# A change to a kernel

A Trainium2 kernel in raw Bass. Each change is traced through the code before it is run; then its result is given, and at the end why.

## The inputs

From the reference program:

~~~python
D_MODEL = 1024
BATCH = 1
SEQ = 256
DEPTH = 2
CHUNK = 64
EPS = 1e-6
CONV_CH = D_MODEL // 2
CONV_WIDTH = 31
GLA_HEADS = 4
GLA_DK = D_MODEL // 16
GLA_DV = D_MODEL // 8
GLA_GATE_RANK = 16
GLA_GATE_TAU = 16.0
FOX_HEADS = 16
FOX_HD = D_MODEL // FOX_HEADS
Q_BLOCK = 128
PEER_HEADS = 8
PEER_NKEYS = 128
PEER_N = PEER_NKEYS * PEER_NKEYS
PEER_QDIM = 256
PEER_TOPK = 16
PEER_TOKEN_BLOCK = 128
EVEN_IN = 2 * CONV_CH + 2 * GLA_HEADS * GLA_DK + 2 * GLA_HEADS * GLA_DV + GLA_GATE_RANK
ODD_IN = 3 * FOX_HEADS * FOX_HD + FOX_HEADS
DEPTH_2 = 1
N_Q_HEADS = 8
N_KV_HEADS = 2
HEAD_DIM = 64
Q_GROUP = N_Q_HEADS // N_KV_HEADS
ATT_WIDTH = N_Q_HEADS * HEAD_DIM
KV_WIDTH = N_KV_HEADS * HEAD_DIM
WINDOW = 128
ATT_BLOCK = 128
SGU_WIDTH = D_MODEL // 2
SGU_GROUPS = 8
SGU_GROUP_DIM = SGU_WIDTH // SGU_GROUPS
SGU_CHUNK = 128
N_BRANCHES = 2
IN_WIDTH = ATT_WIDTH + 2 * KV_WIDTH + 2 * SGU_WIDTH + N_BRANCHES * D_MODEL
D_FF = 256 * ((8 * D_MODEL // 3 + 255) // 256)
def setup_inputs(seed=0):
    out = dict(first_inputs(seed))
    for name, value in second_inputs(seed + 1).items():
        if name != "x":
            out[name + "_2"] = value
    return out
def setup_inputs(seed=0):
    import zlib
    import numpy as np
    out = dict(_drawn_inputs(seed))
    spreads = {}
    factors = {'ev_conv_ln_b': 4.533,
     'ev_gate_b': 2.918,
     'od_q_norm_g': 4.445,
     'od_k_norm_g': 4.658,
     'ffn_norm': 3.79,
     'q_norm_2': 8.0,
     'k_norm_2': 8.0,
     'sinks_2': 115.264,
     'sgu_norm_2': 5.371,
     'conv_b_2': 4.786,
     'b_s_2': 3.157,
     'ffn_norm_2': 2.836}
    for name, (base, spread) in spreads.items():
        noise = np.random.default_rng([zlib.crc32(name.encode()), seed]).standard_normal(out[name].shape)
        drawn = base * np.exp(spread * noise) if base else spread * noise
        out[name] = jnp.asarray(drawn.astype(out[name].dtype))
    for name, factor in factors.items():
        out[name] = (out[name] * factor).astype(out[name].dtype)
    return out
~~~

## The kernel

This version passes the check below. Parts that the changes do not touch are left out, as marked.

~~~python
from contextlib import ExitStack
import numpy as np
import concourse.bass as bass
from concourse import mybir
F32 = mybir.dt.float32
F32R = mybir.dt.float32r
BF16 = mybir.dt.bfloat16
F16 = mybir.dt.float16
I32 = mybir.dt.int32
U16 = mybir.dt.uint16
U32 = mybir.dt.uint32
ALU = mybir.AluOpType
ACT = mybir.ActivationFunctionType
AX = mybir.AxisListType
P = 128
T = 256
TB = T // P
D = 1024
KC = D // P
# ... lines 20 to 22 left out
RING = 3
BODY = 6
GROUP_T = 8
QUAD = 4
UNITS = 3
PIECE = 1024
# ... lines 29 to 31 left out
CC = CONV_CH // P
GH, DK, DV, CHUNK, RANK, TAU = 4, 64, 128, 64, 16, 16.0
NCH = T // CHUNK
LEVELS = [32, 16, 8, 4, 2, 1]
# ... lines 36 to 44 left out
G_EV, G_PEER0, G_OD, G_PEER1, G_MIX2, G_FFN2 = range(6)
NORMS = 6
def build(nc, a, out):
    ctx = ExitStack()
    with ctx:
# ... lines 50 to 53 left out
        bank = [ctx.enter_context(nc.psum_tensor(f"bank{i}", [P, 512], F32)) for i in range(8)]
        big = sb("big", [P, 128 * T])
        ring = sb("ring", [P, RING, PIECE])
# ... lines 57 to 61 left out
        one = sb("one", [P, 1])
        ones = one[:, :].to_broadcast([P, P])
# ... lines 64 to 66 left out
        gains = sb("gains", [P, NORMS * KC])
# ... lines 68 to 79 left out
        by_token = big[:, 24576:24576 + TB * D]
# ... lines 81 to 92 left out
        def carve(n, size=1):
            at = cursor[0]
            cursor[0] += n
            assert cursor[0] <= 27904, cursor
            return big[:, at:at + n]
        rt, rr = (big[:, 27904 + i * T:27904 + (i + 1) * T] for i in range(2))
        rr_and_tokens, rr_tokens = big[:, 27904 + T:27904 + 2 * T + TB], big[:, 27904 + 2 * T:27904 + 2 * T + TB]
        sq = big[:, 28672:28672 + KC * T]
# ... lines 101 to 104 left out
        xv, sqv = b3(xT[:, :], KC), b3(sq, KC)
# ... lines 106 to 111 stand in the diff
        cw, cb, lng, lnb = ev_small[:, 0:o], ev_small[:, o:o + 4], ev_small[:, o + 4:o + 8], ev_small[:, o + 8:o + 12]
# ... lines 113 to 120 left out
        e_q, e_k, e_r = carve(2 * T), carve(2 * T), carve(4 * T)
        e_v = carve(TB * GH * DV)
        e_glr = carve(T)
        at_zb = cursor[0]
# ... lines 125 to 132 stand in the diff
        e_o, e_osq, e_orr = carve(4 * T), carve(4 * T), carve(4 * T)
        e_y = carve(KC * T)
        e_mask = carve(7 * P).bitcast(I32)
        e_si, e_ti, e_xr = carve(P).bitcast(I32), carve(P).bitcast(I32), carve(2 * P).bitcast(I32)
# ... lines 137 to 182 left out
        f_half = [sco[:, j * T:(j + 1) * T] for j in range(BODY)]
# ... lines 184 to 190 stand in the diff
            key_scored scores_out gate_shifted gate_exped slots_ready slots_turned turned
            quadrupled matched first_hot second_hot gates_spread gated pool_step dve_step act_step
            ev_z_ready ev_z_in ev_z_log ev_o_log ln_log ev_decay_part ev_fade
            ev_expb ev_expk ev_dif ev_difexp ev_qk_level ev_level ev_level_in ev_kdec ev_kdec_turned ev_kdt
            ev_gate ev_r ev_chunk_sums ev_states ev_o ev_o_out ev_o_sq ev_o_sum ev_o_root ev_y
            conv_input conv_step taps_laid conv_mixed ln_sum ln_centred ln_sq ln_var ln_root ln_normed ev_ya
# ... lines 197 to 200 left out
            sgu_mixed sgu_y merged_out merged ff_half ff_in ff_last ff_silu ff_z ff_gated ff_tap""".split()
# ... lines 202 to 210 stand in the diff
                ("od_in_c", "od_in", 11, POOL), ("od_out", "od_out", 8, POOL),
                ("wq1", "wq1", 16, POOL), ("u1", "u1", HALF, POOL), ("u1b", "u1", HALF, DVE),
                ("v1", "v1", HALF, DVE), ("v1b", "v1", HALF, DVE),
# ... lines 214 to 228 stand in the diff
        of_u = [starts[f"u{layer}"] for layer in range(2)]
# ... lines 230 to 242 left out
        def _(sp):
# ... lines 244 to 276 left out
                    load(piece(at + j), k0 + j)
# ... lines 278 to 284 stand in the diff
                    sp.dma_start(o_fb[:, 0:1], a["od_fb"]).then_inc(g["od_tables_loaded"], 16)
                    sp.dma_start(keysb, a["keys1"]).then_inc(g["keys_loaded"], 16)
                if name == "sb_in":
                    sp.wait_ge(g["x_ready"], 4 * 4)
                    sp.dma_start(s_ws, a["sb_ws"]).then_inc(g["sb_tables_loaded"], 16)
                    sp.dma_start(s_bs, a["sb_bs"]).then_inc(g["sb_tables_loaded"], 16)
                    sp.dma_start(s_norm, a["sb_norm"]).then_inc(g["sb_tables_loaded"], 16)
                    sp.dma_start(f_cw, a["ff_cw"]).then_inc(g["sb_tables_loaded"], 16)
                    sp.dma_start(f_cb, a["ff_cb"]).then_inc(g["sb_tables_loaded"], 16)
            for j in range(4):
                sp.wait_ge(g["x_ready"], 4 * 5 + j + 1)
                sp.dma_start(out[:, j * 512:(j + 1) * 512], xT[:, j * 512:(j + 1) * 512]).then_inc(g["stored"], 16)
            sp.wait_ge(g["stored"], 64)
        @block.gpsimd
        def _(pool):
            steps = [0]
            def step(ins):
                steps[0] += 1
                ins.then_inc(g["pool_step"], 1)
            def settle():
                pool.wait_ge(g["pool_step"], steps[0])
# ... lines 306 to 318 left out
            step(pool.memset(b3(e_reset, NCH)[:, :, 0:1], 0.0))
# ... lines 320 to 326 stand in the diff
                count, t0 = 2 * (T // GROUP_T) * layer + m, i * (3 * GROUP_T) + (m % (T // GROUP_T)) * GROUP_T
# ... lines 328 to 330 left out
                for rows, at, n in ((e_rows, 0, 2), (g_parts[:, :], 2, PARTS)):
                    for r in range(n):
                        v = rows[:, r * T:(r + 1) * T][:, bass.ds(t0, GROUP_T)].rearrange("p (t o) -> p t o", o=1)
                        last = pool.tensor_copy(dst[:, at + r], v.to_broadcast([P, GROUP_T, QUAD]))
                last.then_inc(g["quadrupled"], 1)
            def lows(name, first, end):
                k0 = starts[name] + first
                loops = (end - first) // BODY
# ... lines 339 to 355 stand in the diff
                lows(f"u{layer}", 0, HALF)
# ... lines 357 to 380 left out
                else:
# ... lines 382 to 395 left out
                    pool.wait_ge(g["sb_tables_loaded"], 16 * 5)
# ... lines 397 to 402 left out
                    lows("sb_ab", 0, 8)
                    lows("sb_out", 0, 8)
                    lows("up", 0, 4)
        @block.scalar
        def _(act):
            n, u = [0], [0]
            nh = [0]
# ... lines 410 to 421 stand in the diff
                    act.wait_ge(g["pieces_used"], n[0])
                for j in range(4):
                    ready(j)
                    A(xh[:, 2 * j:2 * j + 2, :], b3(src[:, j * 512:(j + 1) * 512], 2), ACT.Copy).then_inc(g["x_hi_done"], 1)
            def raw_norm(k, each, units):
                def square(j):
                    act.wait_ge(g["x_ready"], 4 * (k - 1) + j + 1)
                    A(sq[:, j * 512:(j + 1) * 512], xT[:, j * 512:(j + 1) * 512], ACT.Square).then_inc(g["norm_squared"], 1)
# ... lines 430 to 516 left out
            def lay_taps(count):
                for w in range(laid[0], min(laid[0] + count, CONV_W)):
                    A(tap_diag[w], ident[:, :], ACT.Copy, scale=cw[:, w * CC + CC - 1:w * CC + CC]).then_inc(g["taps_laid"], 1)
                laid[0] += count
            nc.scalar.preload_act_table_set(LN_EXP)
            highs(1)
            act.wait_ge(g["gains_loaded"], 16)
            for j in range(4):
                act.wait_ge(x_quarter[j], 16)
                for c in (2 * j, 2 * j + 1):
                    last = A(xh[:, c, :], xv[:, c, :], ACT.Copy, scale=gains[:, G_EV * KC + c:G_EV * KC + c + 1])
                last.then_inc(g["ev_raw_hi"], 1)
# ... lines 529 to 571 stand in the diff
                act.wait_ge(g["units_out"], 7 + j)
                for b in range(TB):
# ... lines 574 to 584 stand in the diff
            for r in range(2):
                act.wait_ge(g["ev_o"], r + 1)
# ... lines 587 to 593 stand in the diff
            A(e_r, e_r, ACT.Silu).then_inc(g["ev_r"], 1)
            nc.scalar.preload_act_table_set(LN_EXP)
            highs(24)
            def y_high(j):
                A(xh[:, 2 * j:2 * j + 2, :], b3(e_y[:, j * 512:(j + 1) * 512], 2), ACT.Copy).then_inc(g["x_hi_done"], 1)
            act.wait_ge(g["pieces_used"], 21)
# ... lines 600 to 602 left out
            highs(25)
            act.wait_ge(g["ln_centred"], 4)
            A(e_sq2, e_xc, ACT.Square).then_inc(g["ln_sq"], 1)
            highs(26)
# ... lines 607 to 612 stand in the diff
                  scale=lng[:, c:c + 1]).then_inc(g["ev_ya"], 1)
# ... lines 614 to 618 left out
            highs(n[0] + 2)
            def experts(layer):
                raw_norm(1 + 2 * layer, True, 8)
                for s in range(8):
                    act.wait_ge(g["key_scored"], 8 * layer + s + 1)
                    A(sco[:, s * 512:(s + 1) * 512], bank[4 + s % 4][:, :], ACT.Copy).then_inc(g["scores_out"], 1)
# ... lines 625 to 800 left out
            def last_tap(m, i=0):
# ... lines 802 to 806 left out
                for half in range(2):
                    col = m * 2 + half
                    last = A(f_zc[m % 3][:, half * T:(half + 1) * T], b3(f_z[m % 3], 2)[:, half, 2:ZW], ACT.Identity,
                             scale=f_cw[:, bass.ds(i * 18 + (3 * col + 2), 1)], bias=f_cb[:, bass.ds(i * 6 + col, 1)])
# ... lines 811 to 864 left out
        def _(dve):
# ... lines 866 to 868 left out
            def step(ins):
                steps[0] += 1
                ins.then_inc(g["dve_step"], 1)
            def settle():
                dve.wait_ge(g["dve_step"], steps[0])
            xs, ax = [0], [0]
            def low_pair(src, j):
                dve.wait_ge(g["x_hi_done"], 4 * xs[0] + j + 1)
                c = slice(2 * j, 2 * j + 2)
                V.tensor_tensor(xl[:, c, :], b3(src, KC)[:, c, :], xh[:, c, :].bitcast(F32), ALU.subtract).then_inc(g["x_lo_done"], 1)
            def lows_of(src):
                for j in range(4):
# ... lines 881 to 887 stand in the diff
                dve.wait_ge(g["ax_hi"], i * BODY + (ax[0] + k + 1))
                c = (k0 + k) % RING
                V.tensor_tensor(xl[:, c, :], src(k, i), xh[:, c, :].bitcast(F32), ALU.subtract).then_inc(g["ax_lo"], 1)
            def accumulated(name, count, src):
                k0 = starts[name]
                for k in range(RING):
                    low(k0 + k)
# ... lines 895 to 905 left out
            def raw_norm(k, each, work):
                def add(j):
                    dve.wait_ge(g["norm_squared"], 4 * k + j + 1)
                    settle()
                    ins = V.tensor_tensor(sq[:, 0:512], sq[:, 0:512], sq[:, j * 512:(j + 1) * 512], ALU.add)
# ... lines 911 to 914 left out
                def raw_low(j):
                    dve.wait_ge(g["raw_hi"], 4 * (k - 1) + j + 1)
                    for c in (2 * j, 2 * j + 1):
                        last = V.scalar_tensor_tensor(xl[:, c, :], xv[:, c, :], gains[:, k * KC + c:k * KC + c + 1],
                                                      xh[:, c, :].bitcast(F32), ALU.mult, ALU.subtract)
                    last.then_inc(g["raw_lo"], 1)
# ... lines 921 to 949 left out
            def residual(pieces, each):
# ... lines 951 to 954 left out
                for j in range(4):
# ... lines 956 to 960 left out
                    V.tensor_tensor(v, bank[j if not each else 4 + j][:, :], v, ALU.add).then_inc(g["x_ready"], 1)
                acc[0] += not each
            def blocks(first, end):
                for lv in range(first, end):
                    sh = LEVELS[lv].bit_length() - 1
                    step(V.tensor_scalar(e_xr[:, P:2 * P], e_xr[:, 0:P], sh, None, ALU.arith_shift_right))
                    step(V.tensor_scalar(e_mask[:, 6 * P:7 * P], e_ti, sh, 1, ALU.arith_shift_right, ALU.bitwise_and))
                    settle()
                    step(V.tensor_scalar(e_mask[:, lv * P:(lv + 1) * P], e_xr[:, P:2 * P], 1.0, None, ALU.is_equal))
                    settle()
                    step(V.tensor_tensor(e_mask[:, lv * P:(lv + 1) * P], e_mask[:, lv * P:(lv + 1) * P],
                                         e_mask[:, 6 * P:7 * P], ALU.bitwise_and))
                    settle()
            def scaled(dst, unit, pieces):
# ... lines 975 to 1004 stand in the diff
                V.tensor_scalar(e_zb[:, f * T:(f + 1) * T], bank[5][:, f * T:(f + 1) * T], gb[:, f:f + 1], None,
# ... lines 1006 to 1014 stand in the diff
            settle()
            for f in range(2):
# ... lines 1017 to 1031 stand in the diff
                dve.wait_ge(g["units_out"], 4 if half else 2)
                pair = slice(2 * half, 2 * half + 2)
                V.tensor_tensor(uv[:, pair, CONV_W - 1:UW], b3(e_val, CC)[:, pair], b3(e_sig, CC)[:, pair],
                                ALU.mult).then_inc(g["conv_input"], 1)
                dve.wait_ge(g["conv_input"], half + 1)
            stepped, at_step = [0], [0] * CC
            def tap(c, w):
                if w:
                    dve.wait_ge(g["conv_step"], at_step[c])
                    ins = V.scalar_tensor_tensor(cv[:, c, :], uv[:, c, w:w + T], cw[:, w * CC + c:w * CC + c + 1], cv[:, c, :],
                                                 ALU.mult, ALU.add)
                else:
                    ins = V.tensor_scalar(cv[:, c, :], uv[:, c, 0:T], cw[:, c:c + 1], cb[:, c:c + 1], ALU.mult, ALU.add)
# ... lines 1045 to 1047 left out
            def first_taps(first, end):
                for w in range(first, end):
                    tap(0, w)
                    tap(1, w)
            def three_taps(first, end):
                for j in range(first, end):
                    tap(0, 15 + j)
                    tap(2, 2 * j)
                    tap(1, 15 + j)
                    if j < 15:
                        tap(2, 2 * j + 1)
            atv = e_at.rearrange("p (r c t) -> p r c t", r=2, t=P)
            def take(at, lv):
                if at:
                    dve.wait_ge(g["ev_level_in"], 2 * at)
                else:
                    dve.wait_ge(g["ev_blank"], 1)
                    settle()
                for r in range(2):
                    dve.wait_ge(g["ev_level"], at + 1)
# ... lines 1068 to 1116 stand in the diff
            settle()
            for c, src in ((1, bank[6][:, 0:256]), (2, bank[7][:, 256:512])):
                for f in range(2):
                    e = f * T + c * CHUNK + CHUNK - 1
                    step(V.scalar_tensor_tensor(st[:, c, f], st[:, c - 1, f], e_eb[:, e:e + 1], src[:, f * DV:(f + 1) * DV],
# ... lines 1122 to 1128 stand in the diff
            dve.wait_ge(g["ev_o_root"], 2)
# ... lines 1130 to 1133 left out
            for f in range(2):
                dst = e_y[:, 2 * f * T:2 * (f + 1) * T].rearrange("p (r t) -> p r t", r=2)
                gate = e_r[:, 2 * f * T:2 * (f + 1) * T].rearrange("p (r t) -> p r t", r=2)
# ... lines 1137 to 1153 stand in the diff
            dve.wait_ge(g["pieces_used"], n[0])
            for j in range(4):
                v = xT[:, j * 512:(j + 1) * 512]
                V.tensor_tensor(v, bank[OUT_BANKS[j]][:, :], v, ALU.add).then_inc(g["x_ready"], 1)
            def add_halves(layer, p, i=0):
                dve.wait_ge(g["copied"], i * BODY + (NK * layer + p + 1))
                V.tensor_tensor(big[:, bass.ds(i * BODY * T + p * T, T)], expert_bank(p)[:, 0:T],
                                half_at(p), ALU.add).then_inc(g["summed"], 1)
# ... lines 1162 to 1495 left out
            def convolve(m, i=0):
# ... lines 1497 to 1500 left out
                for tap in range(2):
                    if tap:
                        dve.wait_ge(g["ff_tap"], i * 2 * UNITS + (2 * m + 2))
                    for half in range(2):
                        ins = V.scalar_tensor_tensor(zc[:, half, :], z[:, half, tap:tap + T],
# ... lines 1506 to 1560 left out
        def _(pe):
# ... lines 1562 to 1566 left out
            def raw_units(k, each, units):
# ... lines 1568 to 1587 left out
                for s in range(units):
# ... lines 1589 to 1594 left out
                    for j in range(2):
# ... lines 1596 to 1598 left out
                        else:
                            last = features(dst, w, (wait("raw_hi"), wait("raw_lo")) if s == j == 0 else None)
                        last.then_inc(g["pieces_used"], 1)
# ... lines 1602 to 1606 left out
            def weights(at, i):
                k = n[0] + at
                pe.wait_ge(*low_bits(k, i))
# ... lines 1610 to 1616 stand in the diff
                xs[0] += 1
# ... lines 1618 to 1620 left out
            def features(dst, w, ready=None):
# ... lines 1622 to 1652 left out
            def token_unit():
                if u[0] >= UNITS:
                    pe.wait_ge(g["units_out"], u[0] - UNITS + 1)
                for j in range(2):
                    hi, lo, low_ready = weights_in_turn(j, 0)
                    for b in range(TB):
                        dst, t = unit_bank(u[0])[:, b * T:(b + 1) * T], slice(b * P, (b + 1) * P)
                        for c in range(4):
                            cols = slice(c * T, (c + 1) * T)
                            first = j == 0 and b == 0 and c == 0
                            mm(dst, xh[:, 4 * j + c, t], hi[:, cols], start=first, stop=False, skip_group_check=True)
                            mm(dst, xl[:, 4 * j + c, t], hi[:, cols], start=False, stop=False, skip_group_check=True)
                    low_ready()
                    for b in range(TB):
                        dst, t = unit_bank(u[0])[:, b * T:(b + 1) * T], slice(b * P, (b + 1) * P)
                        for c in range(4):
                            cols = slice(c * T, (c + 1) * T)
                            last = mm(dst, xh[:, 4 * j + c, t], lo[:, cols], start=False, stop=False, skip_group_check=True)
                    last.then_inc(g["pieces_used"], 1)
                n[0] += 2
                u[0] += 1
            def unit(make, pieces=2, at=0, q=0, i=0, ready=None):
                if u[0] + q >= UNITS:
                    pe.wait_ge(g["units_out"], i * UNITS + (u[0] + q - UNITS + 1))
                for j in range(pieces):
                    w = weights_in_turn(at + j, i)
                    make(unit_bank(u[0] + q)[:, j * T:(j + 1) * T], w, ready if j == 0 else None).then_inc(g["pieces_used"], 1)
            def one_unit(make, pieces=2, ready=None):
                unit(make, pieces, ready=ready)
                n[0] += pieces
                u[0] += 1
            def unit_loop(units):
                loops = units // UNITS
                if loops:
                    with pe.Fori(0, loops) as i:
                        for q in range(UNITS):
                            unit(features, 2, 2 * q, q, i)
                n[0] += BODY * loops
                u[0] += UNITS * loops
# ... lines 1692 to 1698 stand in the diff
                    return mm(dst[:, 0:T], lo[:, rows[c]], xh[:, c, :], start=False, stop=False, skip_group_check=True)
                if ready:
                    pe.wait_ge(*low_bits(k, i))
                    for c in range(KC):
                        ready[0](c)
                        mm(dst[:, 0:T], hi[:, rows[c]], xh[:, c, :], start=(c == 0), stop=False, skip_group_check=True)
# ... lines 1705 to 1742 left out
            def clear_banks():
                any_finite = ident[:, :].bitcast(BF16)
                for j in range(4):
                    for half in range(2):
                        mm(bank[4 + j][:, half * T:(half + 1) * T], zeros[:, :], any_finite, start=(half == 0), stop=False,
                           skip_group_check=True)
# ... lines 1749 to 1788 left out
            def first_piece():
                hi, lo, low_ready = weights_in_turn(0, 0)
                dst = unit_bank(0)[:, 0:T]
                for c in range(KC):
                    if c % 2 == 0:
                        pe.wait_ge(g["ev_raw_hi"], c // 2 + 1)
                    mm(dst, hi[:, c * P:(c + 1) * P], xh[:, c, :], start=(c == 0), stop=False)
                for c in range(KC):
                    if c % 2 == 0:
                        pe.wait_ge(g["ev_raw_lo"], c // 2 + 1)
# ... lines 1799 to 1802 left out
                last.then_inc(g["pieces_used"], 1)
# ... lines 1804 to 1816 stand in the diff
            pe.wait_ge(g["units_out"], 1)
            for f in range(2):
                last = mm(bank[5][:, f * T:(f + 1) * T], w_gate2[0:RANK, f * P:(f + 1) * P], e_glr[0:RANK, :], start=True, stop=True)
            last.then_inc(g["ev_z_ready"], 1)
# ... lines 1821 to 1827 stand in the diff
                if at >= 2:
                    pe.wait_ge(g["ev_level_in"], 2 * (at - 1))
                for f in range(2):
                    for b in range(TB):
                        for r in range(2):
                            rows = slice(64 * r, 64 * r + 64)
                            cols = slice(f * T + b * P, f * T + b * P + P)
                            last = mm(bank[4 + 2 * (at % 2) + r][:, (f * TB + b) * P:(f * TB + b + 1) * P],
                                      ke[rows, cols], qe[rows, cols], start=True, stop=True)
                last.then_inc(g["ev_level"], 1)
            def last_chunk_taps(first, end):
                pe.wait_ge(g["conv_input"], 2)
                pe.wait_ge(g["taps_laid"], end)
                for w in range(first, end):
                    at = (CC - 1) * UW + w
# ... lines 1843 to 1860 stand in the diff
# ... lines 1861 to 1867 left out
            pe.wait_ge(g["units_out"], 9)
# ... lines 1869 to 1880 left out
            for r in range(2):
                rows = slice(64 * r, 64 * r + 64)
                for f in range(2):
                    h = 2 * f + r
                    for b in range(TB):
                        dst = bank[6 + r][:, (f * TB + b) * P:(f * TB + b + 1) * P]
                        last = mm(dst, e_v[:, b * 512 + h * DV:b * 512 + (h + 1) * DV], atv[:, r, f, b, :], start=True, stop=False)
                        for c in (2 * b, 2 * b + 1):
                            if c:
# ... lines 1890 to 1896 stand in the diff
            last.then_inc(g["ev_o_sum"], 1)
            last_chunk_taps(22, CONV_W)
            pe.wait_ge(g["units_out"], 11)
            ready = next_split()
            for j in range(8):
# ... lines 1902 to 1905 left out
                for k in range(4):
# ... lines 1907 to 1909 left out
                    for m in range(2):
                        cols = slice(m * 512 + k * P, m * 512 + (k + 1) * P)
                        mm(dst[:, m * T:(m + 1) * T], hi[:, cols], xh[:, chunk, :], start=(half == 0 and k == m == 0), stop=False,
                           skip_group_check=True)
# ... lines 1914 to 2243 left out
~~~

## The check

Each version is built for the chip and then run in the instruction-level simulator with its race detector on. The run must end, and the outputs must be finite and agree with the reference within bounds. A version can fail by a data race, a semaphore race, a deadlock, NaN or inf, wrong values, a read of memory that it has not written, or a refusal by the build. The simulator fills memory that was never written with NaN and refuses most reads of bytes that still belong to an earlier tile.

## Change 1, to the kernel above

~~~diff
--- before.py
+++ after.py
@@ -106,6 +106,7 @@
         x_both = b3(x_parts[:, :], KC)
         xh, xl = x_both[:, :, 0:T], x_both[:, :, T:2 * T]
         h32 = sq
+        xg, xgv = sq, sqv
         cursor[0] = 0
         ev_small = carve(4 * CONV_W + 4 * 3 + 2 + 2)
         o = 4 * CONV_W
@@ -125,8 +126,6 @@
         e_zb, e_az, e_mn, e_ln, e_la, e_b, e_eb, e_kd, e_qb = (carve(2 * T) for _ in range(9))
         e_reset = carve(T)
         e_dif = [carve(2 * T) for _ in LEVELS]
-        e_qe = [carve(2 * T) for _ in range(2)]
-        e_ke = [carve(2 * T) for _ in range(2)]
         e_at = carve(2 * 2 * TB * P)
         e_kdt = carve(TB * 2 * P)
         e_state = carve(3 * 2 * DV)
@@ -184,7 +183,7 @@
         f_bank = [(2, 3), (0, 1), (5, 6)]
         assert f_at + FC * T <= 27904
         rows_dram = nc.dram_tensor("rows_dram", (FH, T), F32).ap()
-        names = """gains_loaded ev_raw_hi ev_raw_lo ev_squares ev_blank ev_tables_loaded tables_loaded keys_loaded od_tables_loaded sb_tables_loaded stored
+        names = """gains_loaded ev_raw_hi ev_raw_lo ev_whole ev_blank ev_tables_loaded tables_loaded keys_loaded od_tables_loaded sb_tables_loaded stored
             consts
             pieces_used units_out copied summed w_hi_done lo_pool lo_dve x_hi_done x_lo_done x_freed ax_hi ax_lo
             norm_squared raw_hi raw_lo raw_used squares_added norm_summed norm_log norm_root bank_done by_token_act by_token_dve turned_back h_ready x_ready
@@ -202,9 +201,9 @@
         g = {n: sem(n) for n in names}
         slot_loaded = [sem(f"slot_loaded{i}") for i in range(RING)]
         x_quarter = [sem(f"x_quarter{i}") for i in range(4)]
-        POOL, DVE = range(2)
+        POOL, DVE, WHOLE = range(3)
         HALF = NK // 2
-        RUNS = [("ev_in", "ev_in", 21, POOL), ("ev_out", "ev_out", 8, POOL),
+        RUNS = [("ev_in", "ev_in", 13, DVE), ("ev_in_b", "ev_in", 8, WHOLE), ("ev_out", "ev_out", 8, DVE),
                 ("wq0", "wq0", 16, POOL), ("u0", "u0", HALF, POOL), ("u0b", "u0", HALF, DVE),
                 ("v0", "v0", HALF, DVE), ("v0b", "v0", HALF, DVE),
                 ("od_in", "od_in", 2, POOL), ("od_in_b", "od_in", 12, DVE),
@@ -214,15 +213,19 @@
                 ("sb_in", "sb_in", 3, POOL), ("sb_in_b", "sb_in", 4, DVE),
                 ("sb_in_c", "sb_in", 24, POOL), ("sb_ab", "sb_ab", 8, POOL), ("sb_out", "sb_out", 8, POOL),
                 ("up", "up", 4, (POOL, DVE)), ("up_b", "up", 2 * FC - 4, DVE), ("down", "down", FC, DVE)]
-        starts, by_dve = {}, []
+        starts, maker = {}, []
         for name, _, count, who in RUNS:
-            starts[name] = len(by_dve)
-            by_dve += [(who[j % 2] if isinstance(who, tuple) else who) == DVE for j in range(count)]
-        total_pieces = len(by_dve)
+            starts[name] = len(maker)
+            maker += [who[j % 2] if isinstance(who, tuple) else who for j in range(count)]
+        total_pieces = len(maker)
+        def highs_up_to(k):
+            return k + 1 - maker[:k + 1].count(WHOLE)
         def low_bits(k, i=0):
-            so_far = by_dve[:k + 1].count(by_dve[k])
-            in_body = by_dve[k + 1:k + 1 + BODY].count(by_dve[k])
-            return g["lo_dve" if by_dve[k] else "lo_pool"], i * in_body + so_far
+            if maker[k] == WHOLE:
+                return g["pieces_used"], k + 1
+            so_far = maker[:k + 1].count(maker[k])
+            in_body = maker[k + 1:k + 1 + BODY].count(maker[k])
+            return g["lo_dve" if maker[k] == DVE else "lo_pool"], i * in_body + so_far
         def unit_bank(u):
             return bank[u % UNITS]
         TURNED = 60
@@ -278,7 +281,7 @@
             loaded = set()
             for name, array, count, _ in RUNS:
                 stream(name, array, count)
-                if name == "ev_in":
+                if name == "ev_in_b":
                     sp.dma_start(keysb, a["keys0"]).then_inc(g["keys_loaded"], 16)
                 if name == "od_in":
                     sp.wait_ge(g["x_ready"], 4 * 2)
@@ -320,7 +323,7 @@
             settle()
             pool.memset(eps[:, :], EPS).then_inc(g["consts"], 1)
             def low(k, i=0, w=0):
-                pool.wait_ge(g["w_hi_done"], i * BODY + (k + 1))
+                pool.wait_ge(g["w_hi_done"], i * BODY + highs_up_to(k))
                 pool.tensor_tensor(w_lo[:, k % RING, :], ring[:, k % RING, :], w_hi[:, k % RING, :].bitcast(F32),
                                    ALU.subtract).then_inc(g["lo_pool"], 1)
             def quadruple(layer, m, i=0):
@@ -339,17 +342,14 @@
                 if loops > 1:
                     with pool.Fori(0, loops) as i:
                         for j in range(BODY):
-                            if not by_dve[k0 + j]:
+                            if maker[k0 + j] == POOL:
                                 low(k0 + j, i)
                 else:
                     loops = 0
                 for j in range(BODY * loops, end - first):
-                    if not by_dve[k0 + j]:
+                    if maker[k0 + j] == POOL:
                         low(k0 + j)
-            lows("ev_in", 0, 3)
             pool.memset(e_at, 0.0).then_inc(g["ev_blank"], 1)
-            lows("ev_in", 3, 21)
-            lows("ev_out", 0, 8)
             for layer in range(2):
                 lows(f"wq{layer}", 0, 16)
                 pool.wait_ge(g["x_lo_done"], (8, 20)[layer])
@@ -410,12 +410,16 @@
             A = nc.scalar.activation
             def high(k, i=0):
                 act.wait_ge(slot_loaded[k % RING], i * (16 * BODY // RING) + 16 * (k // RING + 1))
-                if k >= RING:
-                    act.wait_ge(g["pieces_used"], i * BODY + (k - RING + 1))
+                last = k - RING
+                while last >= 0 and maker[last] == WHOLE:
+                    last -= RING
+                if last >= 0:
+                    act.wait_ge(g["pieces_used"], i * BODY + (last + 1))
                 A(w_hi[:, k % RING, :], ring[:, k % RING, :], ACT.Copy).then_inc(g["w_hi_done"], 1)
             def highs(to):
                 while nh[0] < min(to, total_pieces):
-                    high(nh[0])
+                    if maker[nh[0]] != WHOLE:
+                        high(nh[0])
                     nh[0] += 1
             def split(src, ready):
                 if n[0]:
@@ -529,43 +533,43 @@
             highs(2)
             for j in range(4):
                 A(sq[:, j * 512:(j + 1) * 512], xT[:, j * 512:(j + 1) * 512], ACT.Square).then_inc(g["norm_squared"], 1)
-            highs(3)
+            highs(6)
             act.wait_ge(g["consts"], 1)
             act.wait_ge(g["norm_summed"], 1)
             roots([(rr_and_tokens, bank[4][:, 0:T + TB])], D, "norm_log", "norm_root", G_EV)
-            highs(6)
+            highs(8)
             act.wait_ge(g["ev_z_in"], 2)
             A(e_az, e_zb, ACT.Abs).then_inc(g["act_step"], 1)
             act.wait_ge(g["act_step"], 1)
             A(e_az, e_az, ACT.Exp, scale=-1.0).then_inc(g["act_step"], 1)
             act.wait_ge(g["act_step"], 2)
             A(e_ln, e_az, ACT.Ln, bias=1.0).then_inc(g["ev_z_log"], 1)
-            highs(8)
+            highs(9)
             def gate(half):
                 act.wait_ge(g["units_out"], 3 + 2 * half)
                 v = e_sig[:, half * 512:(half + 1) * 512]
                 A(v, v, ACT.Sigmoid).then_inc(g["ev_gate"], 1)
             gate(0)
             nc.scalar.preload_act_table_set(LN_EXP)
-            highs(9)
+            highs(10)
             act.wait_ge(g["ev_decay_part"], 2)
             A(e_eb, e_b, ACT.Exp).then_inc(g["ev_expb"], 1)
-            act.wait_ge(g["ev_tables_loaded"], 32)
             for lv in range(len(LEVELS)):
                 act.wait_ge(g["ev_dif"], 2 * lv + 2)
                 A(e_dif[lv], e_dif[lv], ACT.Exp).then_inc(g["ev_difexp"], 1)
                 if lv == 2:
-                    highs(10)
+                    highs(11)
             act.wait_ge(g["ev_fade"], 1)
             A(e_kd, e_kd, ACT.Exp).then_inc(g["ev_expk"], 1)
             nc.scalar.preload_act_table(ACT.Sigmoid)
-            highs(11)
-            lay_taps(6)
             highs(12)
+            for j in range(4):
+                for c in (2 * j, 2 * j + 1):
+                    last = A(xgv[:, c, :], xv[:, c, :], ACT.Copy, scale=gains[:, G_EV * KC + c:G_EV * KC + c + 1])
+            last.then_inc(g["ev_whole"], 1)
+            highs(13)
             gate(1)
-            for k in range(13, 17):
-                lay_taps(6)
-                highs(k)
+            act.wait_ge(g["ev_tables_loaded"], 32)
             lay_taps(CONV_W)
             def v_unit(j):
                 act.wait_ge(g["pieces_used"], 15 + 2 * j)
@@ -574,11 +578,8 @@
                     last = A(token_major(e_v, 512, j)[:, b], unit_bank(7 + j)[:, b * T:(b + 1) * T], ACT.Copy,
                              scale=rr_tokens[:, b:b + 1])
                 last.then_inc(g["units_out"], 1)
-            highs(17)
             v_unit(0)
-            highs(19)
             v_unit(1)
-            highs(21)
             nc.scalar.preload_act_table_set(LN_EXP)
             act.wait_ge(g["ev_kdec_turned"], 1)
             A(e_kdt, bank[6][:, :], ACT.Copy).then_inc(g["ev_kdt"], 1)
@@ -587,7 +588,7 @@
                 A(e_o[:, r * 512:(r + 1) * 512], bank[6 + r][:, :], ACT.Copy).then_inc(g["ev_o_out"], 1)
             act.wait_ge(g["ev_o_out"], 2)
             A(e_osq, e_o, ACT.Square).then_inc(g["ev_o_sq"], 1)
-            highs(23)
+            highs(24)
             act.wait_ge(g["ev_o_sum"], 1)
             roots([(e_orr[:, r * 512:(r + 1) * 512], bank[4 + r][:, :]) for r in range(2)], DV, "ev_o_log", "ev_o_root", 0)
             act.wait_ge(g["units_out"], 11)
@@ -607,6 +608,7 @@
             act.wait_ge(g["ln_var"], 1)
             roots([(e_mu[:, 0:T], bank[7][:, 0:T])], CONV_CH, "ln_log", "ln_root", 0)
             nc.scalar.preload_act_table(ACT.Silu)
+            highs(27)
             act.wait_ge(g["ln_normed"], 1)
             for c in range(CC):
                 A(e_y[:, (4 + c) * T:(5 + c) * T], e_xn[:, c * T:(c + 1) * T], ACT.Silu, bias=lnb[:, c:c + 1],
@@ -881,7 +883,7 @@
                     low_pair(src, j)
                 xs[0] += 1
             def low(k, i=0):
-                dve.wait_ge(g["w_hi_done"], i * BODY + (k + 1))
+                dve.wait_ge(g["w_hi_done"], i * BODY + highs_up_to(k))
                 V.tensor_tensor(w_lo[:, k % RING, :], ring[:, k % RING, :], w_hi[:, k % RING, :].bitcast(F32),
                                 ALU.subtract).then_inc(g["lo_dve"], 1)
             def chunk(k0, k, src, i=0):
@@ -975,30 +977,35 @@
                 dve.wait_ge(g["pieces_used"], pieces)
                 V.tensor_tensor(b3(dst, 2), b3(unit_bank(unit)[:, :], 2),
                                 rr.rearrange("p (o t) -> p o t", o=1).to_broadcast([P, 2, T]), ALU.mult).then_inc(g["units_out"], 1)
-            dve.wait_ge(g["gains_loaded"], 16)
-            for j in range(4):
+            def raw_low(j):
                 dve.wait_ge(g["ev_raw_hi"], j + 1)
                 for c in (2 * j, 2 * j + 1):
                     last = V.scalar_tensor_tensor(xl[:, c, :], xv[:, c, :], gains[:, G_EV * KC + c:G_EV * KC + c + 1],
                                                   xh[:, c, :].bitcast(F32), ALU.mult, ALU.subtract)
                 last.then_inc(g["ev_raw_lo"], 1)
-            for j in range(1, 4):
-                dve.wait_ge(g["norm_squared"], j + 1)
-                settle()
-                ins = V.tensor_tensor(sq[:, 0:512], sq[:, 0:512], sq[:, j * 512:(j + 1) * 512], ALU.add)
-                if j < 3:
-                    step(ins)
-                else:
-                    ins.then_inc(g["ev_squares"], 1)
             dve.wait_ge(g["consts"], 1)
             step(V.tensor_tensor(e_xr[:, 0:P], e_si, e_ti, ALU.bitwise_xor))
             settle()
-            blocks(0, 1)
+            blocks(0, 2)
+            dve.wait_ge(g["gains_loaded"], 16)
+            raw_low(0)
+            raw_low(1)
+            low(0)
+            raw_low(2)
+            raw_low(3)
+            low(1)
+            blocks(2, 3)
+            low(2)
+            blocks(3, 4)
+            low(3)
+            blocks(4, 6)
+            step(V.tensor_scalar(e_mask[:, 6 * P:7 * P], e_xr[:, 0:P], 0.0, None, ALU.is_equal))
+            low(4)
             dve.wait_ge(g["norm_root"], 1)
             dve.wait_ge(g["pieces_used"], 1)
             V.tensor_tensor(e_glr, unit_bank(0)[:, 0:T], rr, ALU.mult).then_inc(g["units_out"], 1)
-            blocks(1, 4)
             scaled(e_val[:, 0:512], 1, 3)
+            low(5)
             dve.wait_ge(g["ev_z_ready"], 1)
             dve.wait_ge(g["ev_tables_loaded"], 32)
             for f in range(2):
@@ -1006,9 +1013,8 @@
                                 ALU.add).then_inc(g["ev_z_in"], 1)
             dve.wait_ge(g["ev_z_in"], 2)
             step(V.tensor_scalar(e_mn, e_zb, 0.0, 1.0 / TAU, ALU.min, ALU.mult))
-            blocks(4, 6)
-            step(V.tensor_scalar(e_mask[:, 6 * P:7 * P], e_xr[:, 0:P], 0.0, None, ALU.is_equal))
             scaled(e_sig[:, 0:512], 2, 5)
+            low(6)
             settle()
             dve.wait_ge(g["ev_z_log"], 1)
             step(V.scalar_tensor_tensor(e_la, e_ln, -1.0 / TAU, e_mn, ALU.mult, ALU.add))
@@ -1017,15 +1023,25 @@
                 V.tensor_tensor_scan(e_b[:, f * T:(f + 1) * T], e_reset, e_la[:, f * T:(f + 1) * T], 0.0,
                                      ALU.mult, ALU.add).then_inc(g["ev_decay_part"], 1)
             dve.wait_ge(g["ev_decay_part"], 2)
-            for lv, m in enumerate(LEVELS):
-                bm = e_b.rearrange("p (a m) -> p a m", m=2 * m)
-                dm = e_dif[lv].rearrange("p (a m) -> p a m", m=2 * m)
-                ref = bm[:, :, m - 1:m].to_broadcast([P, 2 * T // (2 * m), m])
-                V.tensor_tensor(dm[:, :, 0:m], ref, bm[:, :, 0:m], ALU.subtract).then_inc(g["ev_dif"], 1)
-                V.tensor_tensor(dm[:, :, m:2 * m], bm[:, :, m:2 * m], ref, ALU.subtract).then_inc(g["ev_dif"], 1)
+            def both_halves(lv):
+                m = LEVELS[lv]
+                return [x.rearrange("p (a m) -> p a m", m=2 * m)[:, :, half * m:(half + 1) * m]
+                        for x in (e_dif[lv], e_b, e_k, e_q) for half in range(2)]
+            def difference(lv):
+                m = LEVELS[lv]
+                lower, upper, b_lower, b_upper = both_halves(lv)[:4]
+                ref = b_lower[:, :, m - 1:m].to_broadcast([P, 2 * T // (2 * m), m])
+                V.tensor_tensor(lower, ref, b_lower, ALU.subtract).then_inc(g["ev_dif"], 1)
+                V.tensor_tensor(upper, b_upper, ref, ALU.subtract).then_inc(g["ev_dif"], 1)
+            for lv in range(3):
+                difference(lv)
+            low(7)
+            for lv in range(3, 6):
+                difference(lv)
             b8 = b3(e_b, 2 * NCH)
             V.tensor_tensor(b3(e_kd, 2 * NCH), b8[:, :, CHUNK - 1:CHUNK].to_broadcast([P, 2 * NCH, CHUNK]), b8,
                             ALU.subtract).then_inc(g["ev_fade"], 1)
+            low(8)
             cv, uv = b3(e_conv, CC), e_u.rearrange("p (c t) -> p c t", c=CC)
             def conv_input(half):
                 dve.wait_ge(g["ev_gate"], half + 1)
@@ -1068,49 +1084,55 @@
                     V.copy_predicated(atv[:, r], e_mask[:, lv * P:(lv + 1) * P].rearrange("p (o t) -> p o t", o=1).to_broadcast([P, 4, P]),
                                       b3(bank[4 + 2 * (at % 2) + r][:, :], 4)).then_inc(g["ev_level_in"], 1)
             def faded(lv):
+                lower, upper = both_halves(lv)[:2]
+                k_lower, q_upper = both_halves(lv)[4], both_halves(lv)[7]
                 dve.wait_ge(g["ev_difexp"], lv + 1)
-                if lv >= 2:
-                    dve.wait_ge(g["ev_level"], lv)
-                V.tensor_tensor(e_qe[lv % 2], e_q, e_dif[lv], ALU.mult).then_inc(g["ev_qk_level"], 1)
-                V.tensor_tensor(e_ke[lv % 2], e_k, e_dif[lv], ALU.mult).then_inc(g["ev_qk_level"], 1)
+                V.tensor_tensor(lower, lower, k_lower, ALU.mult).then_inc(g["ev_qk_level"], 1)
+                V.tensor_tensor(upper, upper, q_upper, ALU.mult).then_inc(g["ev_qk_level"], 1)
             conv_input(0)
-            first_taps(0, 4)
             scaled(e_val[:, 512:1024], 3, 7)
-            first_taps(4, 9)
+            first_taps(0, 2)
+            low(9)
+            first_taps(2, 5)
             scaled(e_sig[:, 512:1024], 4, 9)
-            first_taps(9, 15)
-            conv_input(1)
-            three_taps(0, 1)
+            low(10)
+            first_taps(5, 8)
+            low(11)
+            first_taps(8, 10)
             dve.wait_ge(g["pieces_used"], 11)
             V.scalar_tensor_tensor(b3(e_q, 2), b3(unit_bank(5)[:, :], 2), DK ** -0.5,
                                    rr.rearrange("p (o t) -> p o t", o=1).to_broadcast([P, 2, T]),
                                    ALU.mult, ALU.mult).then_inc(g["units_out"], 1)
-            three_taps(1, 3)
+            low(12)
+            first_taps(10, 15)
+            conv_input(1)
+            three_taps(0, 1)
             scaled(e_k, 6, 13)
             dve.wait_ge(g["units_out"], 7)
             faded(0)
             faded(1)
+            faded(2)
+            three_taps(1, 2)
             dve.wait_ge(g["ev_expk"], 1)
             V.tensor_tensor(e_kd, e_k, e_kd, ALU.mult).then_inc(g["ev_kdec"], 1)
             dve.wait_ge(g["ev_expb"], 1)
             V.tensor_tensor(e_qb, e_q, e_eb, ALU.mult).then_inc(g["ev_kdec"], 1)
             take(0, 6)
             take(1, 0)
-            faded(2)
-            three_taps(3, 5)
+            faded(3)
+            three_taps(2, 4)
             take(2, 1)
-            faded(3)
             take(3, 2)
             faded(4)
-            three_taps(5, 7)
+            faded(5)
+            three_taps(4, 6)
             take(4, 3)
-            faded(5)
             take(5, 4)
-            three_taps(7, 9)
+            three_taps(6, 8)
             dve.wait_ge(g["units_out"], 9)
             scaled(e_r[:, 0:512], 9, 19)
             take(6, 5)
-            three_taps(9, 11)
+            three_taps(8, 9)
             dve.wait_ge(g["ev_chunk_sums"], 1)
             st = e_state.rearrange("p (c f n) -> p c f n", c=3, f=2)
             step(V.tensor_copy(st[:, 0], bank[7][:, 0:256].rearrange("p (f n) -> p f n", f=2)))
@@ -1122,7 +1144,10 @@
                                                 ALU.mult, ALU.add))
                 settle()
             V.memset(neg_row[:, 0:1], 0.0).then_inc(g["ev_states"], 1)
-            three_taps(11, 16)
+            three_taps(9, 16)
+            low(21)
+            low(22)
+            low(23)
             scaled(e_r[:, 512:1024], 10, 21)
             dve.wait_ge(g["conv_mixed"], 1)
             V.tensor_scalar(cv[:, CC - 1, :], bank[3][:, T:2 * T], cb[:, CC - 1:CC], None, ALU.add).then_inc(g["conv_step"], 1)
@@ -1137,17 +1162,22 @@
                 V.tensor_tensor(dst, e_o.rearrange("p (r f t) -> p f r t", r=2, f=2)[:, f], gate, ALU.mult).then_inc(g["ev_y"], 1)
             low_pair(e_y, 0)
             low_pair(e_y, 1)
+            low(24)
             dve.wait_ge(g["ln_sum"], 1)
             for c in range(CC):
                 V.scalar_tensor_tensor(b3(e_xc, CC)[:, c, :], bank[6][:, 0:T], -1.0 / CONV_CH, cv[:, c, :],
                                        ALU.mult, ALU.add).then_inc(g["ln_centred"], 1)
+            low(25)
             dve.wait_ge(g["ln_centred"], 4)
             dve.wait_ge(g["ln_root"], 1)
             V.tensor_tensor(b3(e_xn, CC), b3(e_xc, CC),
                             e_mu[:, 0:T].rearrange("p (o t) -> p o t", o=1).to_broadcast([P, CC, T]),
                             ALU.mult).then_inc(g["ln_normed"], 1)
+            low(26)
             low_pair(e_y, 2)
             low_pair(e_y, 3)
+            low(27)
+            low(28)
             xs[0] += 1
             u[0] = 11
             n[0] = 29
@@ -1610,7 +1640,7 @@
                 return w_hi[:, k % RING, :], w_lo[:, k % RING, :]
             def weights_in_turn(at, i):
                 k = n[0] + at
-                pe.wait_ge(g["w_hi_done"], i * BODY + (k + 1))
+                pe.wait_ge(g["w_hi_done"], i * BODY + highs_up_to(k))
                 return w_hi[:, k % RING, :], w_lo[:, k % RING, :], lambda: pe.wait_ge(*low_bits(k, i))
             def next_split():
                 base = 4 * xs[0]
@@ -1692,7 +1722,7 @@
                 for q in range(units % UNITS):
                     one_unit(features)
             def wide(dst, k, i=0, ready=None, freeing=False):
-                pe.wait_ge(g["w_hi_done"], i * BODY + (k + 1))
+                pe.wait_ge(g["w_hi_done"], i * BODY + highs_up_to(k))
                 hi, lo = w_hi[:, k % RING, :], w_lo[:, k % RING, :]
                 rows = [slice(c * P, (c + 1) * P) for c in range(KC)]
                 def low_weights(c):
@@ -1804,13 +1834,15 @@
                 n[0] += 1
                 u[0] += 1
             first_piece()
+            one_unit(features)
             pe.wait_ge(g["consts"], 1)
-            pe.wait_ge(g["ev_squares"], 1)
-            for c in range(2):
-                mm(bank[4][:, 0:T], ones, sqv[:, c, :], start=(c == 0), stop=(c == 1))
+            for c in range(KC):
+                if c % 2 == 0:
+                    pe.wait_ge(g["norm_squared"], c // 2 + 1)
+                mm(bank[4][:, 0:T], ones, sqv[:, c, :], start=(c == 0), stop=(c == KC - 1))
             for b in range(TB):
-                for c in range(2):
-                    last = mm(bank[4][:, T + b:T + b + 1], sqv[:, c, b * P:(b + 1) * P], one[:, :], start=(c == 0), stop=(c == 1))
+                for c in range(KC):
+                    last = mm(bank[4][:, T + b:T + b + 1], sqv[:, c, b * P:(b + 1) * P], one[:, :], start=(c == 0), stop=(c == KC - 1))
             last.then_inc(g["norm_summed"], 1)
             one_unit(features)
             pe.wait_ge(g["ev_tables_loaded"], 32)
@@ -1821,7 +1853,7 @@
             def level(at, lv):
                 if lv < 6:
                     pe.wait_ge(g["ev_qk_level"], 2 * (lv + 1))
-                    qe, ke = e_qe[lv % 2], e_ke[lv % 2]
+                    qe, ke = e_dif[lv], e_dif[lv]
                 else:
                     pe.wait_ge(g["units_out"], 7)
                     qe, ke = e_q, e_k
@@ -1843,18 +1875,37 @@
                     last = mm(bank[3][:, T:2 * T], tap_diag[w], e_u[:, at:at + T], start=(w == 0), stop=(w == CONV_W - 1))
                 if end == CONV_W:
                     last.then_inc(g["conv_mixed"], 1)
-            for _ in range(5):
+            def whole_unit(by_token):
+                pe.wait_ge(g["units_out"], u[0] - UNITS + 1)
+                pe.wait_ge(g["ev_whole"], 1)
+                for j in range(2):
+                    k = n[0]
+                    pe.wait_ge(slot_loaded[k % RING], 16 * (k // RING + 1))
+                    w = ring[:, k % RING, :]
+                    if by_token:
+                        for b in range(TB):
+                            for c in range(4):
+                                last = mm(unit_bank(u[0])[:, b * T:(b + 1) * T], xgv[:, 4 * j + c, b * P:(b + 1) * P],
+                                          w[:, c * T:(c + 1) * T], start=(j == b == c == 0), stop=False, skip_group_check=True)
+                    else:
+                        for c in range(KC):
+                            last = mm(unit_bank(u[0])[:, j * T:(j + 1) * T], w[:, c * P:(c + 1) * P], xgv[:, c, :],
+                                      start=(c == 0), stop=(c == KC - 1))
+                    last.then_inc(g["pieces_used"], 1)
+                    n[0] += 1
+                u[0] += 1
+            for _ in range(4):
                 one_unit(features)
-            token_unit()
+            whole_unit(True)
             level(0, 6)
             level(1, 0)
-            token_unit()
+            whole_unit(True)
             level(2, 1)
             level(3, 2)
             last_chunk_taps(0, 8)
             level(4, 3)
             level(5, 4)
-            one_unit(features)
+            whole_unit(False)
             level(6, 5)
             pe.wait_ge(g["ev_kdec"], 2)
             pe.wait_ge(g["ev_level_in"], 12)
@@ -1890,7 +1941,7 @@
                                 last = mm(dst[:, (c % 2) * CHUNK:(c % 2 + 1) * CHUNK], st[rows, c - 1, f, :],
                                           e_qb[rows, f * T + c * CHUNK:f * T + (c + 1) * CHUNK], start=False, stop=(c % 2 == 1))
                 last.then_inc(g["ev_o"], 1)
-            one_unit(features)
+            whole_unit(False)
             pe.wait_ge(g["ev_o_sq"], 1)
             for r in range(2):
                 last = mm(bank[4 + r][:, :], ones, e_osq[:, r * 512:(r + 1) * 512], start=True, stop=True)
~~~

### Trace

1. Hunks in order.
 - `xg, xgv = sq, sqv`: a new name for `big` columns 28672 to 30720.
 - `e_qe` and `e_ke` go (2048 columns less).
 - `ev_squares` becomes `ev_whole`.
 - RUNS: `ev_in` becomes 13 DVE pieces plus 8 WHOLE, and `ev_out` becomes DVE. `maker`, `highs_up_to` and `low_bits` are new or changed.
 - SP: the `keysb` load follows `ev_in_b`.
 - Pool: early `lows` go.
 - ACT: `high` skips WHOLE slots, the `highs` calls move, xg is written, and taps are laid later.
 - DVE: the squares sum goes, `low(0..12)` and `low(21..28)` enter, and levels fade in place in `e_dif`.
 - PE: the norm sum takes 8 chunks, `whole_unit` replaces four units, and levels read `e_dif`.

2. Counts. Starts are now 0, 13, 21, 29; 21 and 29 stay, so later runs do not shift. `highs_up_to(12)`=13, `highs_up_to(21)`=22-8=14, `highs_up_to(29)`=22. ACT makes 13 highs for pieces 0 to 12 and then number 14 for piece 21, which agrees. The DVE calls `low` for 0 to 12 and 21 to 28, each once and in order. `low_bits(21)` asks `lo_dve` 14, and `low_bits(28)` asks 21. Pool starts at piece 29 with `lo_pool` 1. No gap.

3. Can `high(21)` overwrite a live w_hi slot? k=21: `last` goes 18, 15 (both WHOLE), then 12; the wait is `pieces_used` 13. Piece 12 was the last user of slot 0. k=22 reaches 10, k=23 reaches 11, k=24 reaches 21. The walk names the true previous user each time.

4. Ring slots. The PE reads `ring` directly after `slot_loaded[k % RING]`. Piece 13: slot 1, value 16*5=80, after loads 1, 4, 7, 10, 13. Piece 20: slot 2, 16*7=112, after 2, 5, ..., 20. Freeing a WHOLE slot is `pieces_used` k+1, incremented on the last matmul of the piece. SP's waits are in left-out lines 244 to 276, so how its loops peel a change of maker is not shown. The WHOLE branch ignores `i`, harmless where a run of 8 makes at most one trip of BODY=6.

5. Does xg collide with the squares? ACT waits `norm_summed` before `roots`, and that increment is on the last norm matmul. By the Trainium skill's TensorE page, matmuls complete in program order, so every PE read of `sqv` is over before the Copy into `xgv`. The WAW against the Squares is ordered by the same chain, since PE waited `norm_squared` 4. `rr` with its tokens ends at 28418, below 28672. Readers wait `ev_whole`, which is on the eighth copy. The next printed writer of `sq` is `raw_norm`, behind `x_ready`. Where `tap_diag` lies is left out; nothing printed puts it on `sq`.

6. Norm sum: eight chunks with start c=0 and stop c=7, in columns 0:T, then T and T+1 of bank 4. Groups run one after another, so a later start clears only bits, never finished data. The scale of the sum is unchanged: it was four pairs folded into two chunks, and now it is eight chunks.

7. Start-up order, hunting a cycle.
 - ACT: high 0, raw_hi, high 1, squares, highs 2 to 5. High 5 needs `pieces_used` 3.
 - PE does piece 0 and then 1, 2 before the norm sum, needing low 0 to 2. The DVE issues these before any wait on `norm_root`.
 - Low 3 and low 4 need highs 3 and 4, which need pieces 1 and 2. These close.
 - PE unit 2 uses pieces 3, 4.
 - Low 5 follows `scaled(e_val, 1, 3)`; high 5 is already made. Low 6 needs high 6, made after `roots` with `pieces_used` 4.

8. Middle.
 - High 8 needs piece 5 (low 5). High 9 needs piece 6 (low 6). Neither waits on `ev_decay_part`, and the DVE reaches that through `ev_z_log`, given before high 8.
 - High 10 sits at lv 2 and needs piece 7, thus low 7, which stands after `difference(2)`. ACT has asked only `ev_dif` 6 there, so no knot.
 - High 11 needs low 8, which the DVE issues after `ev_fade`.
 - `conv_input(0)` needs `gate(0)`: done.
 - Low 9 needs high 9; low 10 high 10; low 11 high 11.
 - The `pieces_used` 11 wait needs low 9 and 10. Low 12 needs high 12 (`pieces_used` 10).
 - `gate(1)` needs `units_out` 5, given by `scaled(e_sig..., 4, 9)`. Piece 12 gives 13, then `scaled(e_k, 6, 13)` gives `units_out` 7.

9. Whole units: u=7 waits `units_out` 5, u=8 waits 6, u=9 waits 7, u=10 waits 8. Pieces 13 to 20 leave n=21 and u=11. `v_unit` waits 15 and 17 match. By token, start occurs once (`j == b == c == 0`); b=1 meets clear bits and overwrites, j=1 adds. Slices `4 * j + c` and `c * T` match `token_unit`. The feature form uses `w[:, c * P:...]` as in `first_piece`; its second start leaves the first half's data. Operands are fp32 in SBUF on both sides and N=256 fits a bank. xg holds x times gain unrounded, so hi plus lo is reproduced.

10. In-place levels. `both_halves` lists dif, b, k, q, each lower then upper, so index 4 is k lower and 7 is q upper. Mask lv takes (s xor t)>>sh equal to 1 with the `e_ti` bit set: t upper, s lower in one block. With ke rows s and qe columns t, only k times fade and q times fade entries are selected; the other products are finite and dropped. For m=1 the halves are width 1, still valid. Is `e_dif[lv]` rewritten while PE reads? Nothing printed writes it after `faded`. `faded` follows `ev_difexp` and `units_out` 7. The removed `ev_level` wait guarded the two-buffer reuse that no longer exists.

11. `e_mask[6]` is scratch in `blocks`; the diagonal is now built after `blocks(4, 6)`, and `take(0, 6)` settles first. Tap ranges cover 0 to 15 and 0 to 16 without repeats; tap 2 begins after `conv_input(1)`. Tables: the `ev_tables_loaded` wait now stands before `lay_taps`, its first printed ACT use.

12. Late part. Lows 21 to 23 wait for ACT after `e_osq`. That needs `ev_o`, whose DVE inputs (`ev_states`, takes) precede low 21. Load 23 needs piece 20, in the unit PE issues before `ev_o_sq`. `scaled(e_r..., 10, 21)` then gives 11 and ACT goes on.
 - Low 24 follows y pairs 0 and 1; high 24 needs piece 21, whose operands then exist.
 - Low 25 needs high 25 after `ln_centred` 4, already issued.
 - High 26 (added `highs(27)`) precedes the `ln_normed` wait, and low 26 follows `ln_normed`.
 - Low 27 and 28 follow pairs 2 and 3, which high 28 needs through piece 25.
 The PE placement of `ln_sum` and `ln_var` is left out, but no printed wait closes a ring.

13. Weighing. No printed line yields a fault. The riskiest new access is PE reading `xgv` and raw `ring`, closed by `ev_whole` with `norm_summed`, and by `slot_loaded` with `pieces_used`. The remaining doubt lies in unseen SP loops and the home of `tap_diag`. The forecast is a pass.

Verdict before the run: it passes the check (chance of passing: 83 in 100).

### Result

The version passed the check.

## Why change 1 passed

A near version deadlocked:

~~~text
DeadlockException: Deadlock detected!
simulate(): machine quiescent with 48 timeline(s) still parked — deadlock:
  core 0 I-113: parked on SemWait { wait: SyncWait { sync_type: semaphore, id: 118, ant_name: Some("lo_dve"), wait_mode: sem_ge_imm, wait_value: Some(19), wait_reg: None }, receive_overhead_ns: 0 }
  core 0 I-1291: parked on SemWait { wait: SyncWait { sync_type: semaphore, id: 116, ant_name: Some("w_hi_done"), wait_mode: sem_ge_reg, wait_value: None, wait_reg: Some("Pool_tmp_1288") }, receive_overhead_ns: 35 }
[cut]
~~~

From that version to this one:

~~~diff
--- before.py
+++ after.py
@@ -609,4 +609,5 @@
             roots([(e_mu[:, 0:T], bank[7][:, 0:T])], CONV_CH, "ln_log", "ln_root", 0)
             nc.scalar.preload_act_table(ACT.Silu)
+            highs(27)
             act.wait_ge(g["ln_normed"], 1)
             for c in range(CC):
@@ -1168,5 +1169,4 @@
                                        ALU.mult, ALU.add).then_inc(g["ln_centred"], 1)
             low(25)
-            low(26)
             dve.wait_ge(g["ln_centred"], 4)
             dve.wait_ge(g["ln_root"], 1)
@@ -1174,4 +1174,5 @@
                             e_mu[:, 0:T].rearrange("p (o t) -> p o t", o=1).to_broadcast([P, CC, T]),
                             ALU.mult).then_inc(g["ln_normed"], 1)
+            low(26)
             low_pair(e_y, 2)
             low_pair(e_y, 3)
~~~

The change puts the `ev_out` lows on the DVE, so they share one queue with the work that ACT waits for. The near version broke at piece 26. `highs_up_to(26)` is 27 - 8 = 19, so `low(26)` waits for `w_hi_done` 19, which only `high(26)` gives. `highs(26)` stops at piece 25.

In the near version the next printed call that can make `high(26)` is `highs(n[0] + 2)`, behind ACT's wait on `ln_normed`. The DVE issued `low(26)` before the instruction that increments `ln_normed`. ACT waited for the DVE and the DVE for ACT.

The message fits. `lo_dve` counts 13 for pieces 0 to 12 and six more for 21 to 26, so 19 is exactly the result of `low(26)`; the parked waiter is likely SP. The `w_hi_done` wait through `Pool_tmp_1288` is likely a Pool wait further on. The lines shown do not include the ACT and DVE waits; they are likely in the cut part.

Here `highs(27)` stands before the `ln_normed` wait, needing only the load of piece 26 (`slot_loaded`) and `pieces_used` 24, and `low(26)` stands after `ln_normed`. By the printed waits either edit alone opens this ring (not run). The rule, that an engine cannot pass a wait in its own order, comes from the code read with the message.

On a chip. No chip run of this version is shown, and a pass in the simulator leaves that open.

The trace in hindsight. The forecast was right. Step 12 decided it: "High 26 (added `highs(27)`) precedes the `ln_normed` wait, and low 26 follows `ln_normed`" names exactly what the near version lacked, though it does not spell out the ring. Steps 2 and 3 supply correct counts: `high(24)` reaches piece 21, and `low_bits(28)` asks 21.

Step 7 is false where it says highs 3 and 4 "need pieces 1 and 2". They wait for `pieces_used` 1 and 2, which pieces 0 and 1 give; the conclusion stands.

Steps 4, 5 and 12 left the SP loops, the place of `tap_diag` and the PE's `ln_sum` and `ln_var` open. The run settles these for the simulator only. Step 13 ranks the `xgv` and `ring` reads as riskiest, while the near failure lay in queue order.

To carry over. When weight-splitting work moves onto an engine that also produces values the splitting partner waits for, check for each piece that the partner's half is issued before its wait on a result that the moved half precedes.
